# A change to a kernel

A Trainium2 kernel in Tile for eight cores. Each change is traced through the code before it is run; then its result is given, and at the end why.

## The inputs

From the reference program:

~~~python
D_MODEL = 2048
BATCH = 1
SEQ = 256
DEPTH = 1
A_HEADS = 8
A_HEAD_DIM = 128
A_WIDTH = A_HEADS * A_HEAD_DIM
MOBA_BLOCK = 256
MOBA_TOPK = 3
MOBA_QBLOCK = 64
R_HEADS = 4
R_QK_DIM = 256
R_V_DIM = 512
R_QK_WIDTH = R_HEADS * R_QK_DIM
R_V_WIDTH = R_HEADS * R_V_DIM
R_CHUNK = 256
_FF_RAW = -(-8 * D_MODEL // 3)
D_FF = -(-_FF_RAW // 256) * 256
EPS = 1e-6
SEQ_ALIGN = 256
kernel_name = "moba_retention_gated_hybrid"
_drawn_inputs = setup_float32
def setup_float32(seed: int = 0) -> dict:
    key = jax.random.key(0)
    ks = jax.random.split(key, 12)
    _, in_cols = _split_points()
    f32 = jnp.float32
    def w(k, shape, fan_in):
        return jax.random.normal(k, shape, f32) * (fan_in ** -0.5)
    def gain(k, shape):
        return 1.0 + 0.02 * jax.random.normal(k, shape, f32)
    return {
        "x": jax.random.normal(ks[0], (BATCH, SEQ, D_MODEL), f32),
        "w_in": w(ks[1], (DEPTH, D_MODEL, in_cols), D_MODEL),
        "w_o_attn": w(ks[2], (DEPTH, A_WIDTH, D_MODEL), A_WIDTH),
        "w_o_ret": w(ks[3], (DEPTH, R_V_WIDTH, D_MODEL), R_V_WIDTH),
        "w_out": w(ks[4], (DEPTH, D_MODEL, D_MODEL), D_MODEL),
        "q_norm": gain(ks[5], (DEPTH, A_HEAD_DIM)),
        "k_norm": gain(ks[6], (DEPTH, A_HEAD_DIM)),
        "norm_mix": gain(ks[7], (DEPTH, D_MODEL)),
        "norm_ffn": gain(ks[8], (DEPTH, D_MODEL)),
        "w_ffn_in": w(ks[9], (DEPTH, D_MODEL, 2 * D_FF), D_MODEL),
        "w_ffn_out": w(ks[10], (DEPTH, D_FF, D_MODEL), D_FF),
    }
def setup_float32(seed=0):
    import zlib
    import numpy as np
    out = dict(_drawn_inputs(seed))
    spreads = {}
    factors = {'q_norm': 8.0, 'k_norm': 8.0, 'norm_mix': 3.675, 'norm_ffn': 4.09}
    for name, (base, spread) in spreads.items():
        noise = np.random.default_rng([zlib.crc32(name.encode()), seed]).standard_normal(out[name].shape)
        drawn = base * np.exp(spread * noise) if base else spread * noise
        out[name] = __import__('jax').numpy.asarray(drawn.astype(out[name].dtype))
    for name, factor in factors.items():
        out[name] = (out[name] * factor).astype(out[name].dtype)
    return out
def setup_inputs():
    return {k: jnp.asarray(v).astype(jnp.bfloat16) for k, v in setup_float32(0).items()}
~~~

## The kernel

This version passes the check below.

~~~python
import numpy as np
from concourse import mybir
import concourse.bass as bass
from concourse.libnrt import PhysicalAddress, get_dma_mask_from_physical, logical_to_physical_core_id
BF = mybir.dt.bfloat16
F32 = mybir.dt.float32
F16 = mybir.dt.float16
ACT = mybir.ActivationFunctionType
ALU = mybir.AluOpType
AX = mybir.AxisListType
EPS = 1e-6
G8 = [list(range(8))]
def input_shard_spec():
    ax = ("core_a", "core_b", "hbm")
    return {
        "w_o_attn": (None, None, ax),
        "w_o_ret": (None, None, ax),
        "w_out": (None, None, ax),
        "w_ffn_out": (None, None, ax),
        "norm_ffn": (None, ax),
    }
HS = 1.0 / 64
def _tables():
    c = np.arange(8)
    lg = np.log(1.0 - 2.0 ** (-5.0 - (c // 2)))
    row = np.stack([-(2.0 ** -(c + 1.0)), -lg, 128.0 * lg - np.log(16.0)], axis=1)
    return np.ascontiguousarray(np.broadcast_to(row[:, None, :], (8, 128, 3)).astype(np.float32))
def _phys(arm, rank):
    base = arm.logical - arm.logical % 8
    return PhysicalAddress.from_phys(logical_to_physical_core_id(base + rank, arm.node_id_4, trn_type="TRN2"))
def kernel(tc, ins, outs):
    nc = tc.nc
    out = outs[0][0]
    x = ins["x"][0]
    w_in = ins["w_in"][0].rearrange("(k p) n -> p k n", p=128)
    w_fi2 = ins["w_ffn_in"][0].rearrange("(k p) (s n) -> p k s n", p=128, s=2)
    w_oa = ins["w_o_attn"][0].rearrange("(k p) n -> p k n", p=128)
    w_or = ins["w_o_ret"][0].rearrange("(k p) n -> p k n", p=128)
    w_ot = ins["w_out"][0].rearrange("(k p) n -> p k n", p=128)
    w_fo = ins["w_ffn_out"][0]
    V, S, T, P = nc.vector, nc.scalar, nc.tensor, nc.gpsimd
    tab_d = nc.inline_tensor(_tables(), name="tab")
    pid = nc.sync.partition_id()
    with tc.sbuf_pool(name="sb", bufs=1) as sb, tc.psum_pool(name="ps", bufs=8) as pp, tc.manual_schedule():
        def st(shape, dt, name, tag=None):
            return sb.tile(shape, dt, name=name, tag=tag or name)
        cnt = [0]
        def bank(dt=F32):
            cnt[0] += 1
            return pp.tile([128, 512 if dt == F32 else 1024], dt, name=f"bk{cnt[0]}", tag="bk")
        QKp = st([128, 2, 512], BF, "qk_pair")
        SRb = st([128, 4], F32, "stat_pair")
        PRb = [st([128, 2, 384], F16, f"qkv_pair{t}") for t in range(2)]
        ORa = st([128, 8, 512], BF, "or_all")
        OAa = st([128, 8, 256], BF, "oa_all")
        MGa = [st([128, 8, 256], BF, f"mg_all{h}") for h in range(2)]
        X1a = st([128, 2, 8, 256], BF, "x1_all")
        SQa = st([128, 2, 8], F32, "sq_all")
        ACa = [st([128, 8, 256], BF, f"ac_all{t}") for t in range(6)]
        OUa = MGa
        allb = [QKp, SRb, *PRb, ORa, OAa, *MGa, X1a, SQa, *ACa]
        hist = []
        def after(d, i, why):
            tc.add_manual_dep(d.ins, i.ins.name,
                              mybir.DependencyInfo(mybir.DependencyClass.Sync, mybir.DependencyReason.DATA),
                              reason=why)
        def load(dst, src, gate=True, behind=None, depth=4):
            d = nc.sync.dma_start(out=dst, in_=src)
            if gate and len(hist) >= depth:
                after(d, hist[-depth], "keep the weight queue short")
            if behind is not None:
                after(d, behind, "leave the queue to the exchange")
            hist.append(d)
            return d
        vecs = st([16, 128], BF, "vecs")
        vec2 = st([4, 128], BF, "vec2")
        idf = st([128, 128], F32, "idf")
        S.dma_start(out=vecs[:], in_=ins["norm_mix"][0].rearrange("(a b) -> a b", b=128))
        P.memset(idf[:], 0.0)
        P.affine_select(out=idf[:], in_=idf[:], compare_op=ALU.not_equal, fill=1.0, base=0, pattern=[[-1, 128]],
                        channel_multiplier=1)
        oneb = st([128, 128], BF, "oneb")
        P.memset(oneb[:], 1.0)
        mh = st([128, 8], F32, "mh")
        P.memset(mh[:], -0.5)
        rel = st([128, 256], F32, "rel")
        P.iota(rel[:], pattern=[[-1, 256]], base=128, channel_multiplier=1, allow_small_or_imprecise_dtypes=True)
        P.dma_start(out=vec2[0:2, :], in_=ins["norm_ffn"][0].rearrange("(a b) -> a b", b=128))
        P.dma_start(out=vec2[2:3, :], in_=ins["q_norm"][:, :])
        P.dma_start(out=vec2[3:4, :], in_=ins["k_norm"][:, :])
        xv = x.rearrange("(t p) c -> p t c", p=128)
        wqk, wvr = [], []
        xs = st([128, 2, 2048], BF, "xs")
        def load_x(q):
            c = slice(q * 512, (q + 1) * 512)
            if q == 1:
                S.dma_start(out=xs[:, :, c], in_=xv[:, :, c])
            else:
                load(xs[:, :, c], xv[:, :, c], gate=False)
        cst = st([128, 3], F32, "cst")
        load_x(0)
        load_x(1)
        for q in range(4):
            w = st([128, 2, 4, 256], BF, f"wqk{q}")
            load(w[:, 0], w_in[:, 4 * q:4 * q + 4, bass.ds((pid % 2) * 1024 + (pid // 2) * 256 + 3072, 256)], gate=q > 1)
            if 0 < q < 3:
                load_x(q + 1)
            load(w[:, 1], w_in[:, 4 * q:4 * q + 4, bass.ds(pid * 256 + 5120, 256)], gate=q > 1)
            if q == 1:
                nc.sync.dma_start(out=cst[:], in_=tab_d[bass.ds(pid, 1), :, :].rearrange("o p f -> p (o f)"))
            wqk.append(w[:, 0])
            wvr.append(w[:, 1])
        def load_half(src_fn, name, n, k0=0, ks=8, tag=None):
            w = st([128, ks, n], BF, name, tag)
            for j in range(0, ks, 4):
                load(w[:, j:j + 4, :], src_fn(k0 + j, 4))
            return w
        def win(base, n):
            return lambda k0, ks: w_in[:, k0:k0 + ks, bass.ds(pid * n + base, n)]
        w8 = []
        for i in range(3):
            w = st([128, 8, 256], BF, f"w8{i}")
            w8.append(w)
        for j in range(0, 8, 4):
            for i in range(3):
                load(w8[i][:, j:j + 4, :], w_in[:, bass.ds((pid % 2) * 8 + j, 4), bass.ds((pid // 2) * 256 + 1024 * i, 256)])
        wgr = [load_half(win(7168, 256), f"wgr{i}", 256, 8 * i) for i in range(2)]
        wga = [load_half(win(9216, 256), f"wga{i}", 256, 8 * i) for i in range(2)]
        wgt = [load_half(win(11264, 256), f"wgt{i}", 256, 8 * i) for i in range(2)]
        wor = [load_half(lambda k0, ks: w_or[:, k0:k0 + ks, :], f"wor{i}", 256, 8 * i) for i in range(2)]
        woa = load_half(lambda k0, ks: w_oa[:, k0:k0 + ks, :], "woa", 256, 0, 8)
        xown = st([128, 2, 256], BF, "xown")
        wot = [st([128, 8, 256], BF, f"wot{i}", f"wgr{i}") for i in range(2)]
        def load_ot(j, behind=None):
            load(wot[j // 2][:, j % 2 * 4:j % 2 * 4 + 4, :], w_ot[:, 4 * j:4 * j + 4, :], behind=behind)
        for j in range(3):
            load_ot(j)
        wfi = []
        nfi = [0]
        def load_fi(n, behind=None):
            while n > 0:
                q, k, u = nfi[0] // 4, nfi[0] // 2 % 2, nfi[0] % 2
                if k == 0 and u == 0:
                    wfi.append(st([128, 2, 1408], BF, f"wfi{q}",
                                  ("wqk0", "wqk1", "wqk2", "wqk3", "wga0", "wga1", "wgt0", "wgt1")[q]))
                m = 2 if u == 0 and n > 1 else 1
                load(wfi[q][:, k, u * 704:(u + m) * 704].rearrange("p (s n) -> p s n", s=m),
                     w_fi2[:, 2 * q + k, u:u + m, bass.ds(pid * 704, 704)], behind=behind, depth=3)
                nfi[0] += m
                n -= m
        wz = st([128, 512], BF, "wz", "sqjunk")
        V.memset(wz[:], 0.0)
        wb = bank()
        for i in range(5):
            T.matmul(wb[:], wz[:, 0:128], wz[:], start=True, stop=True)
        actw = st([128, 1], F32, "actw")
        S.activation(actw[:], wz[:, 0:1], ACT.Tanh)
        idb = st([128, 128], BF, "idb")
        V.tensor_copy(idb[:], idf[:])
        gv = st([128, 16], F32, "gv")
        pidv = nc.vector.partition_id()
        par8 = (pidv % 2) * 8
        with tc.collective(replica_groups=G8, shared_outs=[b[:] for b in allb], sems=21) as cc:
            semi = iter(cc.sems)
            def gather(dst, src):
                sem = next(semi)
                inc = cc.remote_dma_broadcast_einops(dst, src, remote_sem=sem, repeat="R p f -> S p R f")
                cc.wait_inc(sem, inc, acquire=[dst])
            def to_pair(buf, dst_of, src, both):
                sem = next(semi)
                for arm in tc.SwitchCoreId([mybir.EngineType.Pool], n=512):
                    rk = arm.logical % 8
                    to = [_phys(arm, rk ^ 1)] + ([_phys(arm, rk)] if both else [])
                    d = dst_of(rk)
                    dsts = [bass.Dst(d, rid=p.rid, pnc=p.pnc, write_sem=sem.sem) for p in to]
                    kw = dict(dsts=dsts) if both else dict(dst=dsts[0])
                    cc.remote_dma_fused([bass.RemoteDMATransfer(dma_engine_mask=0xffff, src=src, **kw)])
                cc.wait_inc(sem, 32 if both else 16, acquire=[buf])
            sq = st([128, 512], BF, "sqjunk")
            ssx = st([128, 2, 4], F32, "ssx")
            hT = st([128, 16, 256], F16, "hT")
            acc = [bank() for _ in range(4)]
            def x_in(q):
                bv = [bank(BF)[:, 0:512].rearrange("p (k t) -> p k t", k=2) for _ in range(2)]
                for kk in range(4):
                    if q == 0 and kk == 2:
                        pv = bank(BF)
                        T.transpose(pv[:, 0:16], vecs[:, :], idb[0:16, 0:16])
                        V.tensor_scalar(gv[:], pv[:, 0:16], HS, None, ALU.mult)
                    for t in range(2):
                        T.transpose(bv[kk // 2][:, kk % 2, t * 128:(t + 1) * 128],
                                    xs[:, t, (4 * q + kk) * 128:(4 * q + kk + 1) * 128], idb[:])
                V.tensor_tensor(hT[:, 4 * q:4 * q + 2, :], bv[0],
                                gv[:, 4 * q:4 * q + 2].unsqueeze(2).to_broadcast([128, 2, 256]), ALU.mult)
                for kk in range(2, 4):
                    S.activation(hT[:, 4 * q + kk, :], bv[1][:, kk - 2, :], ACT.Copy,
                                 scale=gv[:, 4 * q + kk:4 * q + kk + 1])
            def x_mm(q):
                for e in range(4):
                    for kk in range(4):
                        kt = 4 * q + kk
                        f = dict(start=kt == 0, stop=kt == 15)
                        if e < 2:
                            T.matmul(acc[e][:, 0:256], wqk[q][:, kk, e * 128:(e + 1) * 128], hT[:, kt, :], **f)
                        else:
                            T.matmul(acc[e][:, 0:256], hT[:, kt, (e - 2) * 128:(e - 1) * 128], wvr[q][:, kk, :], **f)
            def x_sq(q):
                for t in range(2):
                    S.activation(sq[:], xs[:, t, q * 512:(q + 1) * 512], ACT.Square, accum_out=ssx[:, t, q:q + 1])
            x_in(0)
            for q in range(4):
                if q < 3:
                    x_in(q + 1)
                x_mm(q)
                x_sq(q)
            hO = st([128, 8, 256], F16, "hO")
            for i in range(2):
                V.tensor_copy(hO[:, 4 * i:4 * i + 4, :], hT[:, bass.ds(par8 + 4 * i, 4), :])
            V.tensor_copy(xown[:], xs[:, :, bass.ds(pidv * 256, 256)])
            r = st([128, 2], F32, "r")
            r0 = st([128, 2], F32, "r0")
            rr2 = st([128, 2], F32, "rr2")
            rh = st([128, 2], F32, "rh")
            dg = st([128, 2, 2, 128], BF, "dg")
            V.tensor_reduce(r0[:], ssx[:], AX.X, ALU.add)
            V.tensor_scalar(r0[:], r0[:], 1.0 / 2048, EPS, ALU.mult, ALU.add)
            P.tensor_tensor(r[:], r0[:], mh[:, 0:2], ALU.pow)
            qko = st([128, 512], BF, "qko")
            V.tensor_copy(qko[:, 0:256], acc[0][:, 0:256])
            S.activation(qko[:, 256:512], acc[1][:, 0:256], ACT.Copy)
            to_pair(QKp[:], lambda rk: QKp[:, rk % 2, :], qko[:], True)
            V.tensor_scalar(r[:], r[:], 1.0 / HS, None, ALU.mult)
            V.tensor_tensor(rr2[:], r[:], r[:], ALU.mult)
            vr = [st([128, 256], BF, f"vr{t}") for t in range(2)]
            for t in range(2):
                S.activation(vr[t][:], acc[2 + t][:, 0:256], ACT.Copy, scale=rr2[:, t:t + 1])
            idh = st([128, 128], F16, "idh")
            V.tensor_copy(idh[:], idf[:])
            id2 = st([128, 128], BF, "id2")
            V.tensor_scalar(id2[:], idf[:], 2.0, None, ALU.mult)
            V.tensor_scalar(rh[:], r[:], 0.5, None, ALU.mult)
            def diag(dst, col, t):
                V.tensor_scalar(dst[:, 0, t, :], idf[:], col, None, ALU.mult)
                V.scalar_tensor_tensor(dst[:, 1, t, :], idf[:], col, dst[:, 0, t, :], ALU.mult, ALU.subtract)
            def spread(b, src):
                for i in range(2):
                    T.matmul(b[:, 0:256], oneb[:], src[:, i].rearrange("p t f -> p (t f)"), start=i == 0, stop=i == 1)
            for t in range(2):
                diag(dg, r[:, t:t + 1], t)
            dmask = st([128, 256], F32, "dmask")
            alb = st([128, 256], F32, "alb")
            S.activation(dmask[:], rel[:], ACT.Exp, bias=cst[:, 2:3], scale=cst[:, 1:2])
            P.affine_select(out=dmask[:], in_=dmask[:], compare_op=ALU.is_ge, fill=0.0, base=0, pattern=[[1, 256]],
                            channel_multiplier=-1)
            P.tensor_scalar(alb[:], rel[:], cst[:, 0:1], None, ALU.mult)
            P.affine_select(out=alb[:], in_=alb[:], compare_op=ALU.is_ge, fill=-1e30, base=128, pattern=[[-1, 256]],
                            channel_multiplier=1)
            def pair_sum(t, src):
                sem = next(semi)
                for arm in tc.SwitchCoreId([mybir.EngineType.Pool], n=512):
                    rk = arm.logical % 8
                    tr_ = []
                    for slot, to, mask in ((1, rk ^ 1, 0x00ff), (0, rk, 0xff00)):
                        p = _phys(arm, to)
                        tr_.append(bass.RemoteDMATransfer(
                            dma_engine_mask=mask, src=src[:, to % 2].rearrange("p a b -> p (a b)"),
                            dst=bass.Dst(PRb[t][:, slot, :], rid=p.rid, pnc=p.pnc, write_sem=sem.sem)))
                    cc.remote_dma_fused(tr_)
                cc.wait_inc(sem, 16, acquire=[PRb[t][:]])
            def qkv(t, mid=None):
                bq, bv_ = bank(), bank()
                for kt in range(8):
                    if kt == 4 and mid is not None:
                        mid()
                    lh = hO[:, kt, t * 128:(t + 1) * 128]
                    for i in range(2):
                        T.matmul(bq[:, i * 256:(i + 1) * 256], lh, w8[i][:, kt, :],
                                 start=kt == 0 and i == 0, stop=kt == 7 and i == 1)
                    T.matmul(bv_[:, 0:256], lh, w8[2][:, kt, :], start=kt == 0, stop=kt == 7)
                part = st([128, 2, 3, 128], F16, f"part{t}")
                V.tensor_scalar(part[:, :, 0:2, :], bq[:].rearrange("p (i a f) -> p a i f", i=2, a=2),
                                r[:, t:t + 1], None, ALU.mult)
                S.activation(part[:, :, 2, :], bv_[:, 0:256].rearrange("p (a f) -> p a f", a=2), ACT.Copy,
                             scale=r[:, t:t + 1])
                pair_sum(t, part)
            inn = []
            def inner():
                for j in range(2):
                    b = bank()
                    n = 256 - 128 * j
                    for e in range(2):
                        T.matmul(b[:, 0:n], QKp[:, 1, e * 256 + j * 128:e * 256 + (j + 1) * 128],
                                 QKp[:, 0, e * 256 + j * 128:e * 256 + 256], start=e == 0, stop=e == 1)
                    s_ = st([128, n], BF, f"inn{j}")
                    V.tensor_tensor(s_[:], b[:, 0:n], dmask[:, 0:n], ALU.mult)
                    inn.append(s_)
            rka = st([128, 2, 2], F32, "rka")
            ssa = st([128, 2, 2], F32, "ssa")
            sqa = st([128, 128], F32, "sqa")
            qf = [st([128, 256], F32, f"qf{t}", f"thg{t}") for t in range(2)]
            qh = [st([128, 256], F16, f"qh{t}") for t in range(2)]
            va = [st([128, 128], BF, f"va{t}") for t in range(2)]
            def an_sum(t):
                V.tensor_tensor(qf[t][:], PRb[t][:, 0, 0:256], PRb[t][:, 1, 0:256], ALU.add)
                for i in range(2):
                    S.activation(sqa[:], qf[t][:, i * 128:(i + 1) * 128], ACT.Square, accum_out=ssa[:, t, i:i + 1])
            def an_pow(t):
                V.tensor_scalar(rka[:, t, :], ssa[:, t, :], 1.0 / 128, EPS, ALU.mult, ALU.add)
                P.tensor_tensor(rka[:, t, :], rka[:, t, :], mh[:, 0:2], ALU.pow)
            def an_scale(t):
                V.tensor_scalar(qh[t][:, 0:128], qf[t][:, 0:128], rka[:, t, 0:1], None, ALU.mult)
                S.activation(qh[t][:, 128:256], qf[t][:, 128:256], ACT.Copy, scale=rka[:, t, 1:2])
            def an_v(t):
                P.tensor_tensor(va[t][:], PRb[t][:, 0, 256:384], PRb[t][:, 1, 256:384], ALU.add)
            sg = [st([128, 256], F32, f"sg{t}") for t in range(2)]
            gb = [None, None]
            def hs(kt, t=None):
                return hT[:, kt, :] if t is None else hT[:, kt, t * 128:(t + 1) * 128]
            def g_r(t, k0=0, k1=16):
                if k0 == 0:
                    gb[t] = bank()
                for kt in range(k0, k1):
                    T.matmul(gb[t][:, 0:256], hs(kt, t), wgr[kt // 8][:, kt % 8, :], start=kt == 0, stop=kt == 15)
            thg = [None, None]
            def g_th(t):
                thg[t] = st([128, 256], F32, f"th{t}", f"gs{t}")
                S.activation(thg[t][:], gb[t][:, 0:256], ACT.Tanh, scale=rh[:, t:t + 1])
            def g_sg(t):
                V.scalar_tensor_tensor(sg[t][:], thg[t][:], 1.0, gb[t][:, 0:256], ALU.add, ALU.mult)
            ta = st([128, 2, 256], F32, "ta")
            tr = st([128, 2, 256], F32, "tr")
            gbank = {}
            def gate_mm(w, ct, k0=0, k1=16):
                key = (id(w), ct)
                if key not in gbank:
                    gbank[key] = bank()
                for kt in range(k0, k1):
                    T.matmul(gbank[key][:, 0:256], w[kt // 8][:, kt % 8, ct * 128:(ct + 1) * 128], hs(kt),
                             start=kt == 0, stop=kt == 15)
            def gate_ev(w, dst, ct):
                t_ = st([128, 256], F32, "gtmp", tag="gtmp")
                V.tensor_tensor(t_[:], gbank[id(w), ct][:, 0:256], rB[:], ALU.mult)
                S.activation(dst[:, ct, :], t_[:], ACT.Tanh, scale=0.5)
            gqk = st([128, 1], F32, "gqk")
            gvh = st([128, 2], F32, "gvh")
            qkT = st([128, 2, 2, 128], F16, "qkT")
            def qk_T():
                ptb = [bank(F16), bank(F16)]
                for i in range(2):
                    for t in range(2):
                        T.transpose(ptb[i][:, t * 128:(t + 1) * 128], qh[t][:, i * 128:(i + 1) * 128], idh[:])
                V.tensor_scalar(qkT[:, 0].rearrange("p t f -> p (t f)"), ptb[0][:, 0:256], gqk[:], None, ALU.mult)
                S.activation(qkT[:, 1].rearrange("p t f -> p (t f)"), ptb[1][:, 0:256], ACT.Copy)
            scb = [None]
            pe = [None, None]
            nmx = st([128, 2], F32, "nmx")
            sme = st([128, 2], F32, "sme")
            def scores(t):
                if t == 0:
                    scb[0] = bank()
                n = 128 + 128 * t
                T.matmul(scb[0][:, 128 * t:128 * t + n], qkT[:, 0, t, :],
                         qkT[:, 1, 0:t + 1, :].rearrange("p a b -> p (a b)"), start=True, stop=True)
            def smax(t):
                n = 128 + 128 * t
                s_ = st([128, n], F32, f"s{t}")
                V.tensor_tensor(s_[:], scb[0][:, 128 * t:128 * t + n], alb[:, 256 - n:256], ALU.add)
                V.tensor_reduce(nmx[:, t:t + 1], s_[:], AX.X, ALU.max)
                V.tensor_scalar(nmx[:, t:t + 1], nmx[:, t:t + 1], -1.0, None, ALU.mult)
                pe[t] = st([128, n], F16, f"p{t}")
                S.activation(pe[t][:], s_[:], ACT.Exp, bias=nmx[:, t:t + 1], accum_out=sme[:, t:t + 1])
            def snorm(t):
                V.reciprocal(sme[:, t:t + 1], sme[:, t:t + 1])
                V.tensor_scalar(pe[t][:], pe[t][:], sme[:, t:t + 1], None, ALU.mult)
            def load_ft():
                wft = st([128, 4, 256], BF, "wft", "xs")
                tail = w_fo.rearrange("(j s q) n -> s q j n", j=4, s=2)
                for s in range(2):
                    load(wft[64 * s:64 * s + 64, :, :], tail[s, 640:704, :, :])
                return wft
            qkv(0)
            inner()
            pv2 = bank(BF)
            T.transpose(pv2[:, 0:4], vec2[:, :], idb[0:4, 0:4])
            rb = bank()
            spread(rb, dg)
            rB = st([128, 256], F32, "rB")
            S.activation(rB[:], rb[:, 0:256], ACT.Copy)
            gv2 = st([128, 4], F32, "gv2")
            V.tensor_copy(gv2[:], pv2[:, 0:4])
            V.tensor_scalar(gqk[:], gv2[:, 2:3], gv2[:, 3:4], 128.0 ** -0.5, ALU.mult, ALU.mult)
            V.tensor_scalar(gvh[:], gv2[:, 0:2], 0.5, None, ALU.mult)
            y = bank()
            bst = st([128, 2, 6], F32, "bst")
            sta = st([128, 2, 2], F32, "sta")
            def ret_y():
                T.matmul(y[:, 0:256], inn[0][:, 0:128], vr[0][:], start=True, stop=True)
                T.matmul(y[:, 256:512], inn[0][:, 128:256], vr[0][:], start=True, stop=False)
                T.matmul(y[:, 256:512], inn[1][:], vr[1][:], start=False, stop=True)
                for t in range(2):
                    V.bn_stats(bst[:, t, :], y[:, t * 256:(t + 1) * 256])
                for t in range(2):
                    V.bn_aggr(sta[:, t, :], bst[:, t, :])
                to_pair(SRb[:], lambda rk: SRb[:], sta[:].rearrange("p a b -> p (a b)"), False)
                an_sum(0)
            qkv(1, ret_y)
            an_pow(0)
            an_v(0)
            an_scale(0)
            g_r(0)
            g_r(1)
            g_th(0)
            var = st([128, 2], F32, "var")
            s2 = st([128, 2], F32, "s2")
            nm = st([128, 2], F32, "nm")
            df = st([128, 4], F32, "df")
            sm = st([128, 2, 2], F32, "sm")
            V.tensor_tensor(df[:], sta[:].rearrange("p a b -> p (a b)"), SRb[:], ALU.subtract)
            V.tensor_tensor(sm[:].rearrange("p a b -> p (a b)"), sta[:].rearrange("p a b -> p (a b)"), SRb[:], ALU.add)
            dm = df[:].rearrange("p (t s) -> p t s", s=2)[:, :, 0]
            V.tensor_tensor(var[:], dm, dm, ALU.mult)
            V.scalar_tensor_tensor(var[:], var[:], 0.5, sm[:, :, 1], ALU.mult, ALU.add)
            V.scalar_tensor_tensor(var[:], var[:], 0.5, rr2[:], ALU.mult, ALU.mult)
            V.tensor_scalar(var[:], var[:], EPS, None, ALU.add)
            P.tensor_tensor(s2[:], var[:], mh[:, 0:2], ALU.pow)
            an_sum(1)
            an_pow(1)
            an_v(1)
            V.scalar_tensor_tensor(s2[:], s2[:], 0.5, rr2[:], ALU.mult, ALU.mult)
            V.scalar_tensor_tensor(nm[:], sm[:, :, 0], -0.5, s2[:], ALU.mult, ALU.mult)
            g_sg(0)
            z = [st([128, 256], F32, f"z{t}", f"zz{t}") for t in range(2)]
            orr = [st([128, 256], BF, f"orr{t}") for t in range(2)]
            def ret_z(t):
                S.activation(z[t][:], y[:, t * 256:(t + 1) * 256], ACT.Identity, bias=nm[:, t:t + 1],
                             scale=s2[:, t:t + 1])
            g_th(1)
            ret_z(0)
            an_scale(1)
            ret_z(1)
            g_sg(1)
            P.tensor_tensor(orr[0][:], z[0][:], sg[0][:], ALU.mult)
            V.tensor_tensor(orr[1][:], z[1][:], sg[1][:], ALU.mult)
            gate_mm(wga, 0, 0, 12)
            qk_T()
            gate_mm(wga, 0, 12, 16)
            po = [bank(BF), bank(BF)]
            gate_mm(wga, 1, 0, 3)
            for t in range(2):
                for e in range(2):
                    T.transpose(po[e][:, t * 128:(t + 1) * 128], orr[t][:, e * 128:(e + 1) * 128], idb[:])
            orb = st([128, 512], BF, "orb")
            V.tensor_copy(orb[:, 0:256], po[0][:, 0:256])
            S.activation(orb[:, 256:512], po[1][:, 0:256], ACT.Copy)
            gather(ORa[:], orb[:])
            scores(0)
            scores(1)
            smax(0)
            smax(1)
            gate_ev(wga, ta, 0)
            snorm(0)
            snorm(1)
            gate_mm(wga, 1, 3, 16)
            gate_mm(wgt, 0, 0, 10)
            ptp = bank(F16)
            T.transpose(ptp[:, 0:128], pe[0][:], idh[:])
            T.transpose(ptp[:, 128:256], pe[1][:, 0:128], idh[:])
            T.transpose(ptp[:, 256:384], pe[1][:, 128:256], idh[:])
            pT = st([128, 384], F16, "pT")
            V.tensor_copy(pT[:], ptp[:, 0:384])
            gate_mm(wgt, 0, 10, 13)
            oT = bank()
            T.matmul(oT[:, 0:256], va[0][:], pT[:, 0:256], start=True, stop=False)
            T.matmul(oT[:, 128:256], va[1][:], pT[:, 256:384], start=False, stop=True)
            oab = st([128, 256], BF, "oab")
            last = V.tensor_copy(oab[:], oT[:, 0:256])
            gather(OAa[:], oab[:])
            load_ot(3, behind=last)
            gate_ev(wga, ta, 1)
            gate_mm(wgt, 0, 13, 16)
            gate_ev(wgt, tr, 0)
            gate_mm(wgt, 1)
            gate_ev(wgt, tr, 1)
            wft = load_ft()
            load_fi(2)
            def oproj(h):
                bA, bR = [bank(), bank()], bank()
                t2 = st([128, 2, 128], F32, f"m2{h}", "s1")
                m = st([128, 2, 128], BF, f"mg{h}")
                hsl = slice(h * 128, (h + 1) * 128)
                for ct in range(2):
                    c = slice(ct * 128, (ct + 1) * 128)
                    for k in range(16):
                        o0 = (k % 2) * 256 + h * 128
                        T.matmul(bR[:, c], wor[k // 8][:, k % 8, c], ORa[:, k // 2, o0:o0 + 128],
                                 start=k == 0, stop=k == 15)
                V.scalar_tensor_tensor(t2[:], tr[:, :, hsl], 1.0, bR[:, 0:256].rearrange("p (c f) -> p c f", c=2),
                                       ALU.add, ALU.mult)
                t1 = st([128, 2, 128], F32, f"m1{h}", "gtmp")
                for ct in range(2):
                    c = slice(ct * 128, (ct + 1) * 128)
                    for k in range(8):
                        T.matmul(bA[ct][:, 0:128], woa[:, k, c], OAa[:, k, hsl], start=k == 0, stop=k == 7)
                    V.scalar_tensor_tensor(t1[:, ct, :], ta[:, ct, hsl], 1.0, bA[ct][:, 0:128], ALU.add, ALU.mult)
                    last = V.tensor_tensor(m[:, ct, :], t1[:, ct, :], t2[:, ct, :], ALU.add)
                gather(MGa[h][:], m[:].rearrange("p c f -> p (c f)"))
                load_fi(3 if h == 0 else 1, behind=last)
            x1T = []
            s1q = []
            def wout(h):
                b = [bank()[:, 0:128] for _ in range(2)]
                for ct in range(2):
                    T.matmul(b[ct], xown[:, h, ct * 128:(ct + 1) * 128], id2[:], start=True, stop=False)
                for ct in range(2):
                    for k in range(16):
                        T.matmul(b[ct], wot[k // 8][:, k % 8, ct * 128:(ct + 1) * 128],
                                 MGa[h][:, k // 2, (k % 2) * 128:(k % 2 + 1) * 128], start=False, stop=k == 15)
                g_ = st([128, 256], BF, f"xg{h}")
                S.activation(g_[:, 0:128], b[0], ACT.Copy, scale=gvh[:, 0:1])
                last = V.tensor_scalar(g_[:, 128:256], b[1], gvh[:, 1:2], None, ALU.mult)
                gather(X1a[:, h], g_[:])
                load_fi(2, behind=last)
                s_ = st([128, 256], BF, f"sq1{h}")
                for ct in range(2):
                    S.activation(s_[:, ct * 128:(ct + 1) * 128], b[ct], ACT.Square, scale=0.5)
                x_ = st([128, 256], BF, f"x1T{h}")
                for ct in range(2):
                    V.tensor_scalar(x_[:, ct * 128:(ct + 1) * 128], b[ct], 0.5, None, ALU.mult)
                x1T.append(x_)
                s1q.append(s_)
            x1t = []
            def x1tok(h):
                b = bank(BF)
                for ct in range(2):
                    T.transpose(b[:, ct * 128:(ct + 1) * 128], x1T[h][:, ct * 128:(ct + 1) * 128], idb[:])
                x_ = st([128, 256], BF, f"x1t{h}")
                S.activation(x_[:], b[:, 0:256], ACT.Copy)
                x1t.append(x_)
            def ssq1(h):
                b = bank()
                for ct in range(2):
                    T.matmul(b[:, 0:1], s1q[h][:, ct * 128:(ct + 1) * 128], oneb[:, 0:1], start=ct == 0, stop=ct == 1)
                c_ = st([128, 1], F32, f"sqc{h}")
                V.tensor_copy(c_[:], b[:, 0:1])
                gather(SQa[:, h, :].unsqueeze(2), c_[:])
            c2 = st([128, 2], F32, "c2")
            d2 = st([128, 2, 2, 128], BF, "d2")
            def r2col():
                V.tensor_reduce(c2[:], SQa[:], AX.X, ALU.add)
                V.tensor_scalar(c2[:], c2[:], 1.0 / 2048, EPS, ALU.mult, ALU.add)
                P.tensor_tensor(c2[:], c2[:], mh[:, 0:2], ALU.pow)
                for h in range(2):
                    diag(d2, c2[:, h:h + 1], h)
            r2f = st([128, 256], F32, "r2f")
            osc = st([128, 2], F32, "osc")
            def r2mm():
                b = bank()
                spread(b, d2)
                S.activation(r2f[:], b[:, 0:256], ACT.Copy)
                V.scalar_tensor_tensor(osc[:], c2[:], 0.5, c2[:], ALU.mult, ALU.mult)
            fb = []
            G, U = 0, 1
            KM = 10
            def where(t, gu):
                if gu == G:
                    return t, 0
                return (5, 256) if t == 4 else (t + 1, 256)
            def fi(kt, h0, h1, segs):
                wt = wfi[kt // 2][:, kt % 2, :]
                rhs = X1a[:, h0:h1, kt // 2, (kt % 2) * 128:(kt % 2 + 1) * 128]
                for t, gu in segs:
                    c = 640 if t == 5 else (t * 128 if gu == G else 768 + t * 128)
                    bk, o = where(t, gu)
                    first = (t, gu) in ((5, G), (0, G)) or (gu == U and t < 4)
                    lastp = (t, gu) == (4, U) or (gu == G and t < 5)
                    T.matmul(fb[bk][:, o + h0 * 128:o + h1 * 128], wt[:, c:c + 128], rhs,
                             start=kt == 0 and h0 == 0 and first, stop=kt == 15 and lastp)
            SEG = [(5, G), (4, U), (0, G), (0, U), (1, G), (1, U), (2, G), (2, U), (3, G), (3, U), (4, G)]
            acs = [st([128, 256], BF, f"acs{t}") for t in range(6)]
            gsb, thb = {}, {}
            def glu_a(t, n=128):
                gsb[t] = st([128, 256], F32, "gs", tag=f"gs{t % 2}")
                thb[t] = st([128, 256], F32, "th", tag=f"us{t % 2}")
                V.tensor_tensor(gsb[t][0:n, :], fb[t][0:n, 0:256], r2f[0:n, :], ALU.mult)
                S.activation(thb[t][0:n, :], gsb[t][0:n, :], ACT.Tanh, scale=0.5)
            def glu_b(t, n=128):
                V.scalar_tensor_tensor(gsb[t][0:n, :], thb[t][0:n, :], 1.0, fb[t][0:n, 0:256], ALU.add, ALU.mult)
            def glu_c(t):
                if t == 5:
                    parts = [(0, 5, 256, 64)]
                else:
                    parts = [(0, t, 256, 64) if t else (0, 5, 0, 64), (64, *where(t, U), 0)]
                for p0, ub, o, q0 in parts:
                    V.tensor_tensor(acs[t][p0:p0 + 64, :], gsb[t][p0:p0 + 64, :], fb[ub][q0:q0 + 64, o:o + 256], ALU.mult)
                n = 64 if t == 5 else 128
                gather(ACa[t][0:n], acs[t][0:n, :])
            wfo = []
            def load_fo():
                for q in range(4):
                    w = st([128, 10, 256], BF, f"wfo{q}", ("w80", "w81", "w82", "woa")[q])
                    for r_ in range(2):
                        rr = 2 * q + r_
                        load(w[:, 5 * r_:5 * r_ + 5, :],
                             w_fo[rr * 704:rr * 704 + 640, :].rearrange("(k p) n -> p k n", p=128), depth=4)
                    wfo.append(w)
            ob = {}
            def ffn_out(h, ts, c0=0, c1=256):
                hsl = slice(h * 128, (h + 1) * 128)
                for t in ts:
                    if t == 5:
                        for j in range(4):
                            T.matmul(ob[h, c0][:, 0:c1 - c0], ACa[5][:, 2 * j, hsl], wft[:, j, c0:c1], start=j == 0, stop=False)
                    else:
                        for rk in range(8):
                            T.matmul(ob[h, c0][:, 0:c1 - c0], ACa[t][:, rk, hsl], wfo[rk // 2][:, 5 * (rk % 2) + t, c0:c1],
                                     start=False, stop=t == 4 and rk == 7)
            def finish(h, c0=0, c1=256):
                o = OUa[h][:, 0, c0:c1]
                V.scalar_tensor_tensor(o, ob[h, c0][:, 0:c1 - c0], osc[:, h:h + 1], x1t[h][:, c0:c1], ALU.mult, ALU.add)
                sem = next(semi)
                for arm in tc.SwitchCoreId([mybir.EngineType.Pool], n=512):
                    rk = arm.logical % 8
                    p = _phys(arm, 0)
                    if rk:
                        mask = get_dma_mask_from_physical(arm.pa.phys, p.phys)
                        cc.remote_dma_fused([bass.RemoteDMATransfer(
                            dma_engine_mask=mask, src=o,
                            dst=bass.Dst(OUa[h][:, rk, c0:c1], rid=p.rid, pnc=p.pnc, write_sem=sem.sem))])
                    else:
                        n = sum(bin(get_dma_mask_from_physical(_phys(arm, k).phys, p.phys)).count("1")
                                for k in range(1, 8))
                        cc.wait_inc(sem, n, acquire=[OUa[h][:, 1:8, c0:c1]])
            def store(h):
                nc.sync.dma_start(out=out[h * 128:(h + 1) * 128, :].rearrange("p (r f) -> p r f", r=8), in_=OUa[h][:])
            oproj(0)
            oproj(1)
            wout(0)
            wout(1)
            load_fi(22)
            load_fo()
            ssq1(0)
            x1tok(0)
            fb.extend(bank() for _ in range(6))
            for kt in range(2):
                fi(kt, 0, 1, SEG)
            ssq1(1)
            x1tok(1)
            r2col()
            for kt in range(2, 4):
                fi(kt, 0, 1, SEG)
            for kt in range(4):
                fi(kt, 1, 2, SEG)
            for kt in range(4, 6):
                fi(kt, 0, 2, SEG)
            r2mm()
            for kt in range(6, KM):
                fi(kt, 0, 2, SEG)
            def fin(t, gu):
                for kt in range(KM, 16):
                    fi(kt, 0, 2, [(t, gu)])
            fin(5, G)
            fin(4, U)
            glu_a(5, 64)
            glu_b(5, 64)
            glu_c(5)
            for t in range(5):
                fin(t, G)
                glu_a(t)
                if t > 0:
                    glu_c(t - 1)
                if t == 3:
                    tl = ACa[5][:].rearrange("p (j s) f -> p j s f", s=2)
                    V.tensor_copy(tl[64:128, :, 0, :], tl[0:64, :, 1, :])
                glu_b(t)
                if t < 4:
                    fin(t, U)
            glu_c(4)
            for key in ((0, 0), (1, 0), (1, 128)):
                ob[key] = bank()
            for t in (5, 0, 1):
                ffn_out(0, (t,))
                for c in (0, 128):
                    ffn_out(1, (t,), c, c + 128)
            ffn_out(0, (2, 3, 4))
            finish(0)
            store(0)
            for c in (0, 128):
                ffn_out(1, (2, 3, 4), c, c + 128)
                finish(1, c, c + 128)
            store(1)
~~~

## The check

Each version is built for the chip and then run in the instruction-level simulator with its race detector on. The run must end, and the outputs must be finite and agree with the reference within bounds. A version can fail by a data race, a semaphore race, a deadlock, NaN or inf, wrong values, a read of memory that it has not written, or a refusal by the build. The simulator fills memory that was never written with NaN and refuses most reads of bytes that still belong to an earlier tile. Tile gives a tile its slot at its first write; tiles of one tag take their slots in the order in which the code first writes them, while other ready work may be reordered; a deadlock over slots is found when the kernel is built.

## Change 1, to the kernel above

~~~diff
--- before.py
+++ after.py
@@ -137,7 +137,7 @@
             load_ot(j)
         wfi = []
         nfi = [0]
-        def load_fi(n, behind=None):
+        def load_fi(n, behind=None, depth=4):
             while n > 0:
                 q, k, u = nfi[0] // 4, nfi[0] // 2 % 2, nfi[0] % 2
                 if k == 0 and u == 0:
@@ -145,7 +145,7 @@
                                   ("wqk0", "wqk1", "wqk2", "wqk3", "wga0", "wga1", "wgt0", "wgt1")[q]))
                 m = 2 if u == 0 and n > 1 else 1
                 load(wfi[q][:, k, u * 704:(u + m) * 704].rearrange("p (s n) -> p s n", s=m),
-                     w_fi2[:, 2 * q + k, u:u + m, bass.ds(pid * 704, 704)], behind=behind, depth=3)
+                     w_fi2[:, 2 * q + k, u:u + m, bass.ds(pid * 704, 704)], behind=behind, depth=depth)
                 nfi[0] += m
                 n -= m
         wz = st([128, 512], BF, "wz", "sqjunk")
@@ -160,7 +160,7 @@
         gv = st([128, 16], F32, "gv")
         pidv = nc.vector.partition_id()
         par8 = (pidv % 2) * 8
-        with tc.collective(replica_groups=G8, shared_outs=[b[:] for b in allb], sems=21) as cc:
+        with tc.collective(replica_groups=G8, shared_outs=[b[:] for b in allb], sems=22) as cc:
             semi = iter(cc.sems)
             def gather(dst, src):
                 sem = next(semi)
@@ -372,12 +372,10 @@
             def snorm(t):
                 V.reciprocal(sme[:, t:t + 1], sme[:, t:t + 1])
                 V.tensor_scalar(pe[t][:], pe[t][:], sme[:, t:t + 1], None, ALU.mult)
-            def load_ft():
-                wft = st([128, 4, 256], BF, "wft", "xs")
-                tail = w_fo.rearrange("(j s q) n -> s q j n", j=4, s=2)
-                for s in range(2):
-                    load(wft[64 * s:64 * s + 64, :, :], tail[s, 640:704, :, :])
-                return wft
+            wft = st([128, 4, 256], BF, "wft", "xs")
+            tail = w_fo.rearrange("(j s q) n -> s q j n", j=4, s=2)
+            def load_ft(s, behind=None):
+                load(wft[64 * s:64 * s + 64, :, :], tail[s, 640:704, :, :], behind=behind)
             qkv(0)
             inner()
             pv2 = bank(BF)
@@ -481,8 +479,8 @@
             gate_ev(wgt, tr, 0)
             gate_mm(wgt, 1)
             gate_ev(wgt, tr, 1)
-            wft = load_ft()
             load_fi(2)
+            load_ft(0)
             def oproj(h):
                 bA, bR = [bank(), bank()], bank()
                 t2 = st([128, 2, 128], F32, f"m2{h}", "s1")
@@ -520,6 +518,8 @@
                 last = V.tensor_scalar(g_[:, 128:256], b[1], gvh[:, 1:2], None, ALU.mult)
                 gather(X1a[:, h], g_[:])
                 load_fi(2, behind=last)
+                if h == 0:
+                    load_ft(1, behind=last)
                 s_ = st([128, 256], BF, f"sq1{h}")
                 for ct in range(2):
                     S.activation(s_[:, ct * 128:(ct + 1) * 128], b[ct], ACT.Square, scale=0.5)
@@ -636,7 +636,7 @@
             oproj(1)
             wout(0)
             wout(1)
-            load_fi(22)
+            load_fi(21, depth=3)
             load_fo()
             ssq1(0)
             x1tok(0)
@@ -675,16 +675,25 @@
                 if t < 4:
                     fin(t, U)
             glu_c(4)
-            for key in ((0, 0), (1, 0), (1, 128)):
-                ob[key] = bank()
-            for t in (5, 0, 1):
-                ffn_out(0, (t,))
-                for c in (0, 128):
-                    ffn_out(1, (t,), c, c + 128)
-            ffn_out(0, (2, 3, 4))
-            finish(0)
+            HV = (0, 128)
+            for h in range(2):
+                for c in HV:
+                    ob[h, c] = bank()
+            def fo(h, ts, cs=HV):
+                for t in ts:
+                    for c in cs:
+                        ffn_out(h, (t,), c, c + 128)
+            for t in (5, 0):
+                for h in range(2):
+                    fo(h, (t,))
+            fo(0, (1, 2, 3))
+            fo(1, (1,), (0,))
+            for c in HV:
+                fo(0, (4,), (c,))
+                finish(0, c, c + 128)
             store(0)
-            for c in (0, 128):
-                ffn_out(1, (2, 3, 4), c, c + 128)
+            fo(1, (1,), (128,))
+            for c in HV:
+                fo(1, (2, 3, 4), (c,))
                 finish(1, c, c + 128)
             store(1)
~~~

### Trace

1. Hunks in order.
 - `load_fi` gains `depth=4`, and its inner `load` uses that instead of the fixed 3. It touches the sync queue and the `wfi` tiles.
 - `sems=21` becomes `sems=22`.
 - `load_ft` becomes a per-half loader. The `st(... "wft", "xs")` call moves earlier (tag `xs`).
 - `load_fi(2)` now precedes `load_ft(0)`.
 - `wout(0)` adds `load_ft(1, behind=last)`.
 - `load_fi(22)` becomes `load_fi(21, depth=3)`.
 - The tail now has four `ob` banks of 128 columns, a new order of `ffn_out`, and two `finish` calls per half `h`.

2. Depth. `if gate and len(hist) >= depth: after(d, hist[-depth], ...)` makes a load wait on an earlier load, the fourth back instead of the third. By the time `load_fi` first runs, `hist` is long, so the index is valid. The edge always points backward to an entry already issued, so it forms no cycle. It is only a throttle; slot reuse rests on Tile's own tracking. This closes.

3. Semaphores. Is 22 the number of `next(semi)` calls?
 - Gathers: ORa, OAa, two MGa, two X1a, two SQa and six ACa make 14.
 - `to_pair` for QKp and SRb makes 2, and `pair_sum` makes 2, giving 18.
 - `finish` was called three times, (0), (1,0) and (1,128), giving 21. It is now called four times, giving 22.
 
 Each call takes its own semaphore, so no wait counts another transfer's increments. The count matches `sems=22`.

4. The `wft` slot. The tile is created before `qkv(0)`, but its slot is taken at the first write, in `load_ft(0)`. Earlier `xs` readers are the transposes in `x_in`, the Squares in `x_sq`, and `V.tensor_copy(xown[:], xs[...])`, all earlier in the code. Could any `xs` access come after the wft write? None does. `load_ft(0)` fills partitions 0-63 and `load_ft(1)` fills 64-127, with `tail[s, 640:704]` as before. The first reader is `ffn_out` at t == 5, after both. The two halves cover the tile, so this closes.

5. Could `load_ft(1, behind=last)` in `wout(0)` hang the sync queue? `last` is the VectorE write of `g_[:, 128:256]`, which needs `b[1]`. That needs `wot` (its last piece is `load_ot(3)`, issued earlier), `MGa[0]` and `xown`. None is loaded later on the sync queue. `load_fi(2, behind=last)`, immediately ahead, carries the same edge. This closes.

6. The w_ffn_in count. The tags give 8 tiles, each with k in {0,1} and u in {0,1}, so 32 units are needed. `nfi` by hand:
 - `load_fi(2)`: q=0, k=0, u=0, n=2, so m=2; nfi=2.
 - `oproj(0)`, n=3: m=2 at nfi=2 (q=0, k=1), giving 4; then n=1, u=0, m=1 (q=1, k=0, u=0), giving 5.
 - `oproj(1)`, n=1: u=1, m=1, giving 6.
 - `wout(0)`, n=2: giving 8. `wout(1)`, n=2: giving 10.
 - The last call was 22, giving 32. It is now 21.

7. The last call traced. It starts at nfi=10 (q=2, k=1, u=0), m=2, giving 12 with n=19. It steps by pairs: a middle trip at nfi=20 is q=5, k=0, m=2, giving 22. After ten pairs nfi=30 and n=1. There q=7, k=1, u=0, and `m = 2 if u == 0 and n > 1 else 1` gives m=1. That trip loads `wfi[7][:, 1, 0:704]`; nfi=31, n=0, and the loop ends. Does another call load the 32nd unit, `wfi[7][:, 1, 704:1408]`? The call sites are the one before `oproj`, those in `oproj` and `wout`, and this one. None follows, and `load_fo` and `load_ft` write other tiles. The unit is never written.

8. Is it read? In `fi`, kt=15 takes `wt = wfi[7][:, 1, :]`. `fin(5, G)` runs kt from 10 to 15 with c=640, so `wt[:, 640:768]` includes columns 704-767, which no load wrote. `fin(4, U)` follows with c=768+512=1280, columns 1280-1407, all unwritten. The later U segments read 768-1279 of the same hole. These matmuls execute on all eight cores.

9. What do those bytes hold? A wfi tile is 2*1408*2 = 5632 bytes per partition. wfi7 uses tag `wgt1`, whose earlier tile is `[128, 8, 256]` BF, 4096 bytes. The hole starts at element 1408+704 = 2112, byte 4224, and ends at byte 5632. It lies wholly beyond the 4096 bytes of wgt1, and the slot is sized to the larger tile. So no tile of that tag ever wrote those bytes: this is memory never written, which the simulator holds as NaN. The first touch is the stationary operand of the kt=15 matmul in `fin(5, G)`.

10. The tail, briefly. The `ob` tiles are made in the order (0,0), (0,128), (1,0), (1,128), and `fo` first writes them in that same order at t=5. Each opens with `start=j == 0` in its own bank, and the Trainium skill's PSUM page says a first_mm matmul clears bits over its whole bank, so sharing would matter; here nothing is shared. For (1,0) the t order is 5, 0, 1, 2, 3, 4; for (1,128) it is 5, 0, then 1 late, then 2, 3, 4. Both stop at t=4. The six `fb` banks are last read by `glu_c(4)`, emitted before the first `ob` write, so the fourth bank can be freed. This closes.

11. `finish(0, c, c+128)` takes 128-column slices of `ob`, `x1t` and `OUa`, the shapes already used for h=1. `store(0)` follows both calls, each with `cc.wait_inc(... acquire=[OUa[h][:, 1:8, c0:c1]])`, so all 256 columns are covered. This closes.

12. Weighing. The semaphores, the wft split, the bank order and the finishing halves all close. The 31-of-32 count does not: it holds on every schedule and every core, and is met in `fin(5, G)`, before any output. The forecast is a read of never-written memory; NaN in the accumulators would be its consequence, the symptom if the read itself were not refused.

Verdict before the run: it reads memory that it has not written, or goes out of bounds (chance of passing: 2 in 100).

### Result

The version read memory that it had not written, or went out of bounds.

~~~text
concourse.bass_interp.WorkerFailure: Worker process crashed during simulation: 1 (exit code 1), 2 (exit code 1), 5 (exit code 1), 6 (exit code 1), 7 (exit code 1), 8 (exit code 1)
Worker 1 raised RuntimeError: Attempt to read data for sbuf tensor wfi7_3012 (id: 147) accessed memory that's partially uninitialized
(The other workers' errors are in this exception's `raised`, and on stderr.)
~~~

## Trying a fix

Steps 6 to 9 of the trace already found this fault. The message's `wfi7_3012` is the tile `wfi[7]`, whose unit `wfi[7][:, 1, 704:1408]` stays unwritten since `load_fi(22)` became `load_fi(21, depth=3)`. The repair has to bring the units to 32, and only the last call lost one.

~~~diff
--- before.py
+++ after.py
@@ -637,5 +637,5 @@
             wout(0)
             wout(1)
-            load_fi(21, depth=3)
+            load_fi(22, depth=3)
             load_fo()
             ssq1(0)
~~~

The calls now ask for 2 + 3 + 1 + 2 + 2 + 22 = 32 units, so the last trip starts at `nfi` 30 with n = 2 and loads both halves of `wfi[7][:, 1]`. No tile, bank or semaphore is added. The remaining risk is a second fault that the read hid: the early `wft` tile in the slot of `xs`, its split loads, or the four output banks and 22 semaphores. The trace closes these, and the count of semaphores agrees. Chance of passing: 92 in 100.

The patched version passed the check.

The run confirms that the missing unit was the whole of what stopped the check, and it showed no second fault behind the read. The patched version was not run on a chip. The patch cures the fault: `load_fi(22, depth=3)` writes the last unit and gives up nothing but the count 21. The `depth` argument, the split `wft` loads and the four output banks stay; they passed together, and no run tested any of them alone.

## Why change 1 failed

The rule that decides the case is that a matmul's read of unwritten bytes is refused; it comes from the check. The number of units comes from the code: `load_fi` fills only as many as its calls ask for, and nothing compares the total with what `fi` reads. Before the change, the 22 of the last call brought the total to the 32 units that `fi` reads. A chip would be harmed too: the code feeds those columns, whatever they hold, into matmuls whose results reach the output (not run).

The trace in hindsight. The forecast was right, and steps 6 to 8 decided it. The run refused the read itself, so step 12's alternative of NaN in the accumulators did not arise. Step 9's bytes recount: the hole runs from 4224 to 5632, and the `wgt1` tile is 4096 bytes. The patched version supports the closures of the semaphores, the `wft` split and the output banks in the simulator; on a chip they are not run.

To carry over. When a change edits the count passed to a loader that keeps a running index, add up every call and compare the total with the units the consumer's loop reads, down to its last trip.
